# A change to a kernel

A Trainium2 kernel in raw Bass. Each change is traced through the code before it is run; then its result is given, and at the end why.

## The inputs

From the reference program:

~~~python
D_MODEL = 1024
BATCH = 1
SEQ = 512
DEPTH = 1
CHUNK = 64
EPS = 1e-6
POOL_WINDOWS = (2, 4, 8, 16)
POOL_WIDTH = D_MODEL
POOL_GROUP = POOL_WIDTH // len(POOL_WINDOWS)
LRU_WIDTH = D_MODEL
LRU_BLOCKS = 16
LRU_BLOCK = LRU_WIDTH // LRU_BLOCKS
CONV_WIDTH = 4
LRU_C = 8.0
SB_HEADS = 8
SB_HEAD_DIM = 128
SB_WIDTH = SB_HEADS * SB_HEAD_DIM
Q_BLOCK = 128
N_BRANCH = 3
IN_COLS = POOL_WIDTH + LRU_WIDTH + 3 * SB_WIDTH + N_BRANCH * D_MODEL
D_FF = ((8 * D_MODEL + 3 * 256 - 1) // (3 * 256)) * 256
DEPTH_2 = 2
ROPE_THETA = 10000.0
NORM_EPS = 1e-6
F32 = jnp.float32
SSM_HEAD_DIM = 64
SSM_HEADS = D_MODEL // SSM_HEAD_DIM
SSM_INNER = SSM_HEADS * SSM_HEAD_DIM
SSM_STATE = 128
SSM_GROUPS = 2
SSM_CONV_CH = SSM_INNER + 2 * SSM_GROUPS * SSM_STATE
DIFF_HEAD_DIM = 64
DIFF_HEADS = D_MODEL // (2 * DIFF_HEAD_DIM)
DIFF_WIDTH = DIFF_HEADS * 2 * DIFF_HEAD_DIM
EVEN_SIZES = (SSM_INNER, SSM_CONV_CH, SSM_HEADS, DIFF_WIDTH, DIFF_WIDTH, DIFF_WIDTH)
S5_WIDTH = D_MODEL // 2
def setup_inputs(seed=0):
    out = dict(first_inputs(seed))
    for name, value in second_inputs(seed + 1).items():
        if name != "x":
            out[name + "_2"] = value
    return out
def setup_inputs(seed=0):
    import zlib
    import numpy as np
    out = dict(_drawn_inputs(seed))
    spreads = {}
    factors = {'norm_mix': 2.905,
     'b_gate': 8.0,
     'b_rg': 8.0,
     'b_ig': 8.0,
     'q_norm': 8.0,
     'k_norm': 8.0,
     'norm_ffn': 3.538,
     'norm_mix_2': 6.0,
     'ev_conv_b_2': 21.839,
     'ev_d_skip_2': 200.0,
     'ev_gate_norm_2': 32.447,
     'ev_subln_2': 36.679,
     'od_lam_re_2': 64.0,
     'od_lam_im_2': 42.28,
     'od_log_step_2': 49.848,
     'od_b_re_2': 60.496,
     'od_b_im_2': 56.696,
     'od_c_re_2': 59.36,
     'od_c_im_2': 57.288,
     'od_d_skip_2': 49.288,
     'od_b_glu_2': 200.0,
     'od_q_norm_2': 47.436,
     'od_kv_norm_2': 47.797,
     'norm_ffn_2': 7.887,
     'norm_final_2': 191.746}
    for name, (base, spread) in spreads.items():
        noise = np.random.default_rng([zlib.crc32(name.encode()), seed]).standard_normal(out[name].shape)
        drawn = base * np.exp(spread * noise) if base else spread * noise
        out[name] = jnp.asarray(drawn.astype(out[name].dtype))
    for name, factor in factors.items():
        out[name] = (out[name] * factor).astype(out[name].dtype)
    return out
~~~

## The kernel

This version passes the check below. Parts that the changes do not touch are left out, as marked.

~~~python
from contextlib import ExitStack
from itertools import chain
import numpy as np
import concourse.bass as bass
from concourse import mybir
F32 = mybir.dt.float32
F32R = mybir.dt.float32r
I32 = mybir.dt.int32
ALU = mybir.AluOpType
ACT = mybir.ActivationFunctionType
AX = mybir.AxisListType
P = 128
S = 512
D = 1024
KT = D // P
ST = S // P
FF = 2816
FT = FF // P
# ... lines 19 to 22 left out
NS = 5
SLOT = 1024
# ... lines 25 to 51 left out
    tiles_of("qk_a") + tiles_of("v_a") + tiles_of("qk_b") + tiles_of("v_b")
# ... lines 53 to 63 left out
PARTS = {}
USE = {}
PSIZE, PSTART = [], []
# ... lines 67 to 77 left out
    PARTS[_name, _t] = _parts
    USE[_name, _t] = []
# ... lines 80 to 83 left out
PANELS, WEIGHT_FLOATS = len(PSIZE), _at
# ... lines 85 to 120 left out
NC_ = _at
# ... lines 122 to 127 left out
NM = _at
# ... lines 129 to 163 left out
NORMS = [("mix", 8, D), ("ffn1", 8, D), ("mix2", 8, D), ("gate", 8, D), ("ffn2", 8, D), ("mix3", 8, D),
         ("cq", 3, 384), ("ckv", 2, 256), ("ffn3", 8, D), ("final", 8, D)]
NORM, SQ_BASE, ADD_BASE = {}, {}, {}
_at = 0
for _i, (_name, _n, _w) in enumerate(NORMS):
    NORM[_name], SQ_BASE[_name], ADD_BASE[_name] = _i, _at, _at - _i
    _at += _n
BROAD = ("ffn1", "ffn2", "ffn3")
COLS = {n: i for i, n in enumerate(n for n, _, _ in NORMS if n not in BROAD)}
H_BASE = {n: KT * i for i, n in enumerate(("mix", "ffn1", "mix2", "ffn2", "mix3", "ffn3"))}
X_BASE = {n: KT * i for i, n in enumerate(("out1", "down1", "out2b", "down2", "out3b", "down3"))}
class Link:
    def __init__(self, eng, sem):
        self.eng, self.sem, self.count = eng, sem, 0
# ... lines 178 to 181 left out
def run(fill, n):
    for _ in range(n):
        if next(fill, fill) is fill:
            return
def steps_done(items, pattern, steps):
    ends, at = [], 0
# ... lines 188 to 190 left out
    done, at = {}, 0
# ... lines 192 to 198 left out
def build(nc, xt, weights, vectors, late, consts, masks, w_gates, positions, out):
    ctx = ExitStack()
    with ctx:
        def sb(name, shape, dt=F32):
            return ctx.enter_context(nc.sbuf_tensor(name, shape, dt))
        def sem(name):
            return ctx.enter_context(nc.semaphore(name))
        X = sb("X", [P, KT, S])
        at_w = nc.sbuf_base
        w_raw = sb("w_raw", [P, NS, SLOT])
        w_lo = nc.alloc_sbuf_tensor_at("w_lo", [P, NS, SLOT], F32R, offset=at_w)
        w_hi = sb("w_hi", [P, NS, SLOT], F32R)
        V_ = sb("V_", [P, NV])
        C_ = sb("C_", [P, NC_])
        CR = sb("CR", [P, NM], F32R)
        T = sb("T", [P, 4, S])
        ACC = sb("ACC", [P, S])[:]
        SQ = sb("SQ", [P, S])[:]
# ... lines 217 to 219 left out
        RT = cols[:, 0:4]
        RT2 = cols[:, 4:8]
        ROOT = cols[:, 8:12]
        RTG = cols[:, 16:20]
        at_h = nc.sbuf_base
        H32 = sb("H32", [P, 2, KT, S])
        H = nc.alloc_sbuf_tensor_at("H", [P, 2, KT, S], F32R, offset=at_h)
# ... lines 227 to 230 left out
        ps = ctx.enter_context(nc.psum_tensor("ps", [P, 8, S], F32))
        def vec(name, i=0, n=1):
            at = VCOL[name][0] + i
            return V_[:, at:at + n]
        def con(name, rows=slice(0, P)):
            at, n = CCOL[name]
            return C_[rows, at:at + n]
# ... lines 238 to 248 left out
        def area(at, *shape):
            n = int(np.prod(shape))
            assert at + n <= ARENA, (at, n)
            return shaped(A[:, at:at + n], shape)
        def rounded(at, n=S):
# ... lines 254 to 259 left out
        HX = (lambda k: H[:, 0, k, :]), (lambda k: H[:, 1, k, :])
# ... lines 261 to 265 left out
        MASKS32 = area(12288, NM)
# ... lines 267 to 287 left out
        GU = parts_at(0, FT * S)
# ... lines 289 to 342 left out
        def h_tile(i):
            return H32[:, i // 8, i % 8, :]
# ... lines 345 to 352 left out
        SINES = [[T[:, 0, :], T[:, 1, :]], [T[:, 2, :], T[:, 3, :]], [h_tile(0), h_tile(1)], [h_tile(2), h_tile(3)]]
        S5X = [h_tile(6), h_tile(7)]
        S5G = [h_tile(8), h_tile(9)]
# ... lines 356 to 361 stand in the diff
            return H32[:, pair % 2, 4 * a:4 * a + 4, :]
        def lvec(name, i=0, n=1):
            at = LCOL[name][0] + i
            return LATE_[:, at:at + n]
        DTN = small[:, 64:128].rearrange("p (t h) -> p t h", t=ST)
        CN = small[:, 128:192].rearrange("p (t h) -> p t h", t=ST)
        s5 = small[:, 64:256].rearrange("p (a b) -> p a b", a=12)
        s_xin = [sem(f"x_loaded{i}") for i in range(4)]
        s_vec, s_con, s_msk, s_late, s_gw, s_pos = (sem("vectors_loaded"), sem("consts_loaded"), sem("masks_loaded"), sem("late_loaded"),
                                             sem("gate_w_loaded"), sem("positions_loaded"))
        w_loaded = [sem(f"w_loaded{i}") for i in range(NS)]
        w_hi_ready = [sem(f"w_hi_ready{i}") for i in range(NS)]
        w_ready = [sem(f"w_ready{i}") for i in range(NS)]
        gemm_done = sem("gemm_done")
        bank_free = [sem(f"bank_free{i}") for i in range(5)]
        v_own, a_own = sem("v_own"), sem("a_own")
        s_sq, s_sqadd, s_acc, s_ncol, s_root, s_rt, s_nspread = (
# ... lines 379 to 385 stand in the diff
            sem("head_sq_ready"), sem("head_sum_ready"), sem("head_mean_ready"), sem("head_rms_ready"),
            sem("head_reciprocal_ready"), sem("head_spread"), sem("qk_ready"))
        s_v, s_vhalf = sem("v_ready"), sem("v_half_summed")
        s_z, s_zf, s_l, s_sp, s_aft, s_aftf, s_arg, s_w, s_o, s_of = (
            sem("z_ready"), sem("z_read"), sem("ln_ready"), sem("keep_ready"), sem("after_ready"),
            sem("after_read"), sem("arg_ready"), sem("w_ready"), sem("o_ready"), sem("o_read"))
# ... lines 392 to 419 left out
            sem("b_spread"), sem("c_spread"), sem("taps_ready"), sem("direct_ready"), sem("states_ready"))
        s_yc = sem("y_s5_ready")
        s_turn, s_gelu, s_regrouped, s_gs = sem("turns_ready"), sem("gelu_ready"), sem("s5_regrouped"), sem("s5_copied")
# ... lines 423 to 428 stand in the diff
        FILL_A = [(tile, 8) for tile in tiles_of("qk_b")] + [item for t in range(2) for item in ((("v_b_half", t), 8), (("v_b", t), 8))]
        PATTERN_A = (6,) * 11 + (7, 7, 6, 5, 5)
        DONE_A = steps_done(FILL_A, PATTERN_A, 16)
# ... lines 432 to 453 left out
        def _(sp):
            def panel(p):
                if p >= NS:
                    sp.wait_ge(gemm_done, p - NS + 1)
                src = weights[PSTART[p]:PSTART[p] + P * PSIZE[p]].rearrange("(p c) -> p c", p=P)
                sp.dma_start(w_raw[:, p % NS, 0:PSIZE[p]], src).then_inc(w_loaded[p % NS], 16)
            def x_part(i):
                sp.dma_start(X[:, 2 * i:2 * i + 2, :],
                             xt[2 * P * i:2 * P * i + 2 * P, :].rearrange("(k p) s -> p k s", p=P)
                             ).then_inc(s_xin[i], 16)
            panel(0)
# ... lines 465 to 477 stand in the diff
            state = {"lo": 0}
            def lo_to(end):
                for p in range(state["lo"], min(end, PANELS)):
                    n = PSIZE[p] // 2
                    pool.wait_ge(w_hi_ready[p % NS], p // NS + 1)
                    for c in (slice(0, n), slice(n, 2 * n)):
                        sub = nc.gpsimd.tensor_tensor(w_lo[:, p % NS, c], w_raw[:, p % NS, c],
                                                      w_hi[:, p % NS, c].bitcast(F32), ALU.subtract)
                    sub.then_inc(w_ready[p % NS], 1)
                state["lo"] = max(state["lo"], end)
            lo_to(last_panel("down2") + 3)
            pool.wait_ge(gemm_done, last_panel("down2") + 1)
# ... lines 490 to 492 left out
            lo_to(PANELS)
        @block.tensor
        def _(pe):
            mm_ = nc.tensor.matmul
            def units(tile, x, arrive=None):
                (bank, use), = USE[tile]
                kt = PARTS[tile][-1][1] + PARTS[tile][-1][2]
                if use:
                    pe.wait_ge(bank_free[bank], use)
                for p, k0, n in PARTS[tile]:
                    pe.wait_ge(w_ready[p % NS], p // NS + 1)
                    for k in range(k0, k0 + n):
                        if arrive:
                            pe.wait_ge(arrive[0], arrive[1] + k + 1)
                        c = slice(P * (k - k0), P * (k - k0) + P)
                        wh, wl, xh, xl = w_hi[:, p % NS, c], w_lo[:, p % NS, c], r(x[0](k)), r(x[1](k))
                        mm_(ps[:, bank, :], r(wh), xh, start=(k == 0), stop=False)
                        mm_(ps[:, bank, :], r(wh), xl, start=False, stop=False)
                        mm = mm_(ps[:, bank, :], r(wl), xh, start=False, stop=(k == kt - 1))
                        if k == k0 + n - 1:
                            mm.then_inc(gemm_done, 1)
                        yield
            def token_units(tile, x):
                kt = PARTS[tile][-1][1] + PARTS[tile][-1][2]
                for q in range(ST):
                    bank, use = USE[tile][q // 2]
                    if q % 2 == 0 and use:
                        pe.wait_ge(bank_free[bank], use)
                    o = ps[:, USE[tile][q // 2][0], 256 * (q % 2):256 * (q % 2) + 256]
                    for p, k0, n in PARTS[tile]:
                        pe.wait_ge(w_ready[p % NS], p // NS + 1)
                        for k in range(k0, k0 + n):
                            c = slice(256 * (k - k0), 256 * (k - k0) + 256)
                            wh, wl = w_hi[:, p % NS, c], w_lo[:, p % NS, c]
                            xh, xl = r(x[0](k)[:, P * q:P * q + P]), r(x[1](k)[:, P * q:P * q + P])
                            mm_(o, xh, r(wh), start=(k == 0), stop=False)
                            mm_(o, xh, r(wl), start=False, stop=False)
                            mm = mm_(o, xl, r(wh), start=False, stop=(k == kt - 1))
                            if tile[0] == "v_b" and q == 1 and k == kt - 1:
                                mm.then_inc(s_vhalf, 1)
                            if q == ST - 1 and k == k0 + n - 1:
                                mm.then_inc(gemm_done, 1)
                            if k % 2:
                                yield
            def tile(name, t, x, arrive=None):
                for _ in units((name, t), x, arrive):
                    pass
# ... lines 540 to 545 stand in the diff
                    mm = mm_(ps[:, bank, b:b + 1], ACC[:, P * b:P * b + P], con("ones")[:, 0:1], start=True, stop=True)
                mm.then_inc(s_ncol, 1)
            def norm_sums(n):
                pe.wait_ge(s_acc, NORM[n] + 1)
                pe.wait_ge(s_rr, NORM[n])
                mm_(ps[:, 7, :], con("ones"), ACC, start=True, stop=True).then_inc(s_nspread, 1)
            def norm_spread(n, bank=7, rt=RT):
                pe.wait_ge(s_rt, COLS[n] + 1)
                if NORM[n]:
                    pe.wait_ge(s_rr, NORM[n])
                for b in range(ST):
                    mm = mm_(ps[:, bank, P * b:P * b + P], rt[:, b:b + 1].to_broadcast([P, P]), con("ident"),
                             start=True, stop=True)
                mm.then_inc(s_nspread, 1)
            def head_sums(g):
# ... lines 561 to 563 left out
                for q in range(4):
                    mm = mm_(ps[32 * q:32 * q + 32, 4, :], con("ones")[:, 0:32], SQH[4 * (g % 2) + q],
                             start=True, stop=True)
                mm.then_inc(s_hnmm, 1)
            def head_spread(i):
                pe.wait_ge(s_hnr, i // 4 + 1)
                if i % 8:
                    pe.wait_ge(s_qk, i)
                else:
                    pe.wait_ge(s_hnq, i // 4 + 2)
# ... lines 574 to 582 stand in the diff
                if t == 5:
                    norm_spread("mix")
                    head_sums(0)
            fill = token_units(("v_a", 0), HX)
            run(fill, 5)
            head_sums(1)
            run(fill, 16)
            pe.wait_ge(s_cr, 1)
            fill = token_units(("v_a", 1), HX)
            for i in range(8):
                run(fill, 2)
                head_spread(i)
            run(fill, 16)
            def logits(c):
                n, j = c // 4, 3 - c % 4
                if c < 2:
                    pe.wait_ge(bank_free[2 + c], uses_through(2 + c, "v_a"))
# ... lines 600 to 603 left out
                mm_(ps[:, 2 + c % 2, 0:P], mask("ident"), mask("neg_keep"), start=False, stop=True).then_inc(s_z, 1)
# ... lines 605 to 654 left out
            def mix_units(t):
                pe.wait_ge(s_p, 2 * (t // 2) + 2)
                return units(("pool_mix", t), (lambda k: POOLED[0](t // 2 * 2 + k), lambda k: POOLED[1](t // 2 * 2 + k)))
            def fill_b():
                for t in range(8):
                    yield from units(("pool_in", t), HX)
                for t in range(8):
                    yield from units(("lru_in", t), HX)
                    yield from mix_units(t)
            attend(1, fill_b(), PATTERN_B)
            def gated(i, x, ready, between=None):
                for j in range(4):
                    tile(f"gate{i}", 2 * j, HX)
                    tile(f"gate{i}", 2 * j + 1, HX)
# ... lines 669 to 688 left out
            together("out1", (0, 1), OM, (s_mg, 0))
            for t in range(2, 8):
                tile("out1", t, OM)
            def ffn(k):
                norm = f"ffn{k}"
                together(f"up{k}", (0, 1), HX, (s_h, H_BASE[norm]))
                norm_sums(norm)
# ... lines 696 to 702 stand in the diff
            norm_cols("mix2")
            tile("dt", 0, HX)
            norm_spread("mix2")
            def turn_dt():
                pe.wait_ge(s_dt0, 1)
                for st in range(ST):
                    mm = nc.tensor.transpose(ps[:, 5, 16 * st:16 * st + 16], DT_RAW[0:16, P * st:P * st + P],
                                             con("ident", slice(0, 16))[:, 0:16])
                mm.then_inc(s_dtt, 1)
            def decay_sums():
                pe.wait_ge(s_dta, 1)
                pe.wait_ge(s_rr, NORM["mix2"] + 1)
# ... lines 715 to 722 left out
            for t in range(2, 12):
                tile("xbc", t, HX)
# ... lines 725 to 728 left out
            def turn_x(t):
# ... lines 730 to 734 left out
                for st in range(ST):
                    mm = nc.tensor.transpose(ps[:, 6 + t % 2, P * st:P * st + P],
                                             XB[:, t, CONV_PAD + P * st:CONV_PAD + P * st + P], con("ident"))
# ... lines 738 to 756 left out
            def rotate(i):
# ... lines 758 to 761 left out
                mm_(ps[:, 2, :], con("rot64"), QD[p][:, n, :], start=True, stop=True).then_inc(s_rot, 1)
# ... lines 763 to 791 left out
            for b in (2, 3):
                pe.wait_ge(bank_free[b], uses_through(b, "z"))
            pe.wait_ge(s_xtf, KT)
# ... lines 795 to 829 left out
            def value_sums(head):
# ... lines 831 to 834 left out
                else:
                    pe.wait_ge(s_rr, NORM["gate"] + 1)
# ... lines 837 to 918 left out
                    mm = nc.tensor.transpose(ps[:, 5 - b % 2, P * q:P * q + P], BW[:, n // 16, n % 16, :], con("ident"))
                mm.then_inc(s_s5t, 1)
            def regroup_in(m):
                pe.wait_ge(s_od, 7 + m)
                if m == 1:
                    pe.wait_ge(s_rr, NORM["ckv"] + 1)
# ... lines 925 to 960 left out
            def outputs_of(s):
# ... lines 962 to 967 left out
                else:
                    pe.wait_ge(bank_free[2], uses_through(2, "od_in"))
# ... lines 970 to 976 left out
            def rotate_mla(i):
# ... lines 978 to 980 left out
                else:
                    pe.wait_ge(s_od, 6)
                    pe.wait_ge(bank_free[3], uses_through(3, "od_in"))
# ... lines 984 to 1058 left out
            def fill_mla():
# ... lines 1060 to 1063 left out
                for t in range(4):
                    yield from units(("glu", t), YG)
                pe.wait_ge(s_yc, 4)
                for t in range(8):
                    yield from units(("out3a", t), YC)
            fill = fill_mla()
            mla_scores(1)
            for s in range(16):
                pair, i = divmod(s, 4)
                n = MLA_FILL[s]
                run(fill, n // 2)
# ... lines 1075 to 1086 left out
                for a in range(2):
                    bank, at = turned_bank(s, a)
                    for kb in range(i + 1):
                        mm = nc.tensor.transpose(ps[:, bank, at + P * kb:at + P * kb + P],
                                                 T[:, 2 * (s % 2) + a, P * kb:P * kb + P], con("ident"))
# ... lines 1092 to 1096 left out
                run(fill, n - n // 2)
                if i == 0 and pair:
                    mla_values(pair - 1)
            run(fill, 1000)
            mla_values(3)
            together("out3b", (0, 1), YD, (s_ym, 0))
# ... lines 1103 to 1110 stand in the diff
            A_ = nc.scalar.activation
            state = {"hi": 0}
            def hi_to(end):
                for p in range(state["hi"], min(end, PANELS)):
                    act.wait_ge(w_loaded[p % NS], 16 * (p // NS + 1))
                    nc.scalar.copy(w_hi[:, p % NS, 0:PSIZE[p]], w_raw[:, p % NS, 0:PSIZE[p]]
                                   ).then_inc(w_hi_ready[p % NS], 1)
                state["hi"] = max(state["hi"], end)
            def finished(name, t):
                hi_to(last_panel(name, t) + 4)
                act.wait_ge(gemm_done, last_panel(name, t) + 1)
            def square(n, k, src):
                if k == 0:
                    A_(ACC, src, ACT.Square).then_inc(s_sq, 1)
                else:
                    if ADD_BASE[n] + k > 1:
                        act.wait_ge(s_sqadd, ADD_BASE[n] + k - 1)
                    A_(SQ, src, ACT.Square).then_inc(s_sq, 1)
            def root_all(n):
                act.wait_ge(s_nspread, NORM[n] + 1)
                A_(R, ps[:, 7, :], ACT.Sqrt, bias=con("eps"), scale=1.0 / D).then_inc(s_root, 1)
# ... lines 1132 to 1152 stand in the diff
            def copy_qk(half, t):
                name = ("qk_a", "qk_b")[half]
                i, (bank, _) = 8 * half + t, USE[name, t][0]
                if i >= 8:
                    act.wait_ge(s_hnmm, i // 4 - 1)
                A_(SQH[i % 8], ps[:, bank, :], ACT.Square).then_inc(s_hn, 1)
                nc.scalar.copy(QK[half][t], ps[:, bank, :]).then_inc(bank_free[bank], 1)
            def head_roots(g):
                act.wait_ge(s_hnq, g + 1)
                link(A_(HM[g % 2], HM[g % 2], ACT.Ln, bias=con("eps"), scale=1.0 / P))
                A_(HM[g % 2], HM[g % 2], ACT.Exp, scale=-0.5).then_inc(s_hnrms, 1)
            def copy_rows(tile, dst, ready, rms=True, rows=range(ST)):
                for q in rows:
                    bank = USE[tile][q // 2][0]
                    link(A_(dst(q), ps[:, bank, 256 * (q % 2):256 * (q % 2) + 256], ACT.Copy,
                            scale=RT[:, q:q + 1] if rms else 1.0))
                    if q % 2:
                        act.sem_inc(bank_free[bank], 1)
                if ready:
                    act.sem_inc(ready, 1)
            for t in range(8):
                finished("qk_a", t)
                copy_qk(0, t)
                if t == 3:
                    root("mix")
            nc.scalar.preload_act_table_set("natural_log_exp_and_others")
            hi_to(last_panel("v_a", 0) + 3)
            head_roots(0)
            head_roots(1)
            act.wait_ge(s_rt, 1)
# ... lines 1183 to 1185 left out
            def log_terms(c):
# ... lines 1187 to 1191 left out
                link(A_(t, t, ACT.Exp, scale=-1.0))
                A_(t, t, ACT.Ln, bias=1.0).then_inc(s_l, 1)
# ... lines 1194 to 1234 left out
            def gate_sigmoid(i, t):
# ... lines 1236 to 1238 left out
                A_(T[:, q, :], T[:, q, :], ACT.Sigmoid, bias=vec("b_gate", 8 * i + t)).then_inc(s_sig, 1)
                hi_to(last_panel(f"gate{i}", t) + 5)
            def lru_acts(j, ahead):
                pair = ((2 * j, 0), (2 * j + 1, 1))
                hi_to(ahead)
                for t, q in pair:
# ... lines 1245 to 1247 left out
                    link(A_(T[:, 2 + q, :], ps[:, 4 + 2 * q, :], ACT.Sigmoid, bias=vec("b_rg", t)))
                    act.sem_inc(s_rgact, 1)
                    act.wait_ge(s_rg, 2 * t + 2)
                    link(A_(U[:, t, PAD:], ps[:, 5 + 2 * q, :], ACT.Sigmoid, bias=vec("b_ig", t)))
                    act.sem_inc(s_rgact, 1)
                hi_to(ahead + 1)
                for t, q in pair:
                    link(A_(LT[q], T[:, 2 + q, :], ACT.Exp, scale=small[:, 32 + t:33 + t]))
                for t, q in pair:
                    link(A_(T[:, 2 + q, :], T[:, 2 + q, :], ACT.Tanh, scale=small[:, 16 + t:17 + t]))
                for t, q in pair:
                    A_(T[:, 2 + q, :], T[:, 2 + q, :], ACT.Sqrt, scale=-1.0).then_inc(s_lsq, 1)
            hi_to(last_panel("gate0", 0) + 4)
            lru_acts(0, last_panel("gate0", 0) + 4)
            for i in range(3):
                for j in range(4):
# ... lines 1264 to 1267 left out
                    hi_to(last_panel(f"gate{i}", 2 * j + 1) + 7)
            x_squares("out1", "ffn1")
            def ffn(k, after, beside=None):
                norm = f"ffn{k}"
                hi_to(last_panel(f"up{k}", 1) + 4)
                root_all(norm)
                hi_to(last_panel(f"up{k}", 1) + 5)
                for j in range(FT):
                    hi_to(last_panel(f"up{k}", 2 * j) + 4)
                    act.wait_ge(s_upg, FT * (k - 1) + j + 1)
                    A_(T[:, j % 2, :], T[:, j % 2, :], ACT.Silu).then_inc(s_silu, 1)
# ... lines 1279 to 1285 stand in the diff
            act.wait_ge(s_par, 1)
            link(A_(small[:, 60:62], small[:, 60:62], ACT.Exp))
            act.sem_inc(s_parx, 1)
            hi_to(last_panel("xbc", 1) + 4)
            root("mix2")
            hi_to(last_panel("dt") + 4)
            def dt_exponential():
                act.wait_ge(s_dtt, 1)
                link(A_(DT_E, ps[:, 5, 0:64], ACT.Abs))
                A_(DT_E, DT_E, ACT.Exp, scale=-1.0).then_inc(s_dt1, 1)
# ... lines 1296 to 1305 left out
            for t in range(12):
# ... lines 1307 to 1314 left out
                hi_to(last_panel("xbc", t) + 4)
                act.wait_ge(s_cv, t + 1)
                A_(XB[:, t, CONV_PAD:], T[:, t % 2, :], ACT.Silu).then_inc(s_xs, 1)
                hi_to(last_panel("xbc", t) + 5)
# ... lines 1319 to 1322 left out
            for t in range(8):
                hi_to(last_panel("z", t) + 4)
# ... lines 1325 to 1327 left out
                if t == 3:
                    act.wait_ge(s_ang, 1)
                    link(A_(SIN, ANG, ACT.Sin))
                    A_(COS, ANG, ACT.Sin, scale=0.5).then_inc(s_sin, 1)
# ... lines 1332 to 1335 left out
            def copy_dqkv(tile):
# ... lines 1337 to 1348 left out
                if name == f"dqk{p}":
                    bank = USE[tile][0][0]
                    link(nc.scalar.copy(QD[p][:, t, :], ps[:, bank, :]))
                    act.sem_inc(bank_free[bank], 1)
# ... lines 1353 to 1356 left out
            for s in range(32):
# ... lines 1358 to 1361 left out
                for a in range(2):
                    act.wait_ge(s_seg, 2 * s + a + 1)
                    A_(T[:, 2 * (s % 2) + a, 0:w], ps[:, 4 + a, 0:w], ACT.Exp,
                       bias=CN[:, i, 2 * pair + a:2 * pair + a + 1]).then_inc(s_e, 1)
# ... lines 1366 to 1375 left out
            def exponentials(c):
# ... lines 1377 to 1380 left out
                for a in range(2):
                    b = 50 + 4 * (c % 2) + a
                    link(A_(EX[:, 2 * (c % 2) + a, 0:w], ps[:, 4 + a, 0:w], ACT.Exp,
                            scale=0.125, bias=small[:, b:b + 1], accum_out=small[:, b + 2:b + 3]))
# ... lines 1385 to 1395 left out
            def head_root(head):
                act.wait_ge(s_os, head + 1)
                link(A_(cols[:, 12:16], ps[:, 7, 0:4], ACT.Ln, bias=con("eps"), scale=1.0 / P))
                A_(cols[:, 12:16], cols[:, 12:16], ACT.Exp, scale=-0.5).then_inc(s_or, 1)
# ... lines 1400 to 1432 left out
            act.dma_start(POSM.bitcast(I32), positions.to_broadcast([P, S])).then_inc(s_pos, 16)
            def sines(s):
# ... lines 1435 to 1439 left out
                A_(cs, cs, ACT.Identity, scale=-2.0, bias=con("ones")[:, 0:1]).then_inc(s_tabx, 1)
# ... lines 1441 to 1461 left out
            def turns(s):
                for t in range(4 * s, 4 * s + 4):
                    turn = A_(TURNS[s][:, CH * (t % 4):CH * (t % 4) + CH], lvec("time", 0, CH), ACT.Copy,
                              scale=s5[:, 2, t:t + 1])
# ... lines 1466 to 1500 left out
            A_(COSM, ANGM, ACT.Sin, scale=0.5).then_inc(s_sin, 1)
# ... lines 1502 to 1508 left out
            def latent(name, t):
# ... lines 1510 to 1513 left out
                act.sem_inc(bank_free[bank], 1)
# ... lines 1515 to 1522 left out
            def halve(m):
                act.wait_ge(s_regrouped, 4 + m + 1)
                A_(in_time(GS[:, m, :]), by_tap(ps[:, 3, :]), ACT.Copy, scale=0.5).then_inc(s_gs, 1)
# ... lines 1526 to 1528 left out
            act.wait_ge(gemm_done, last_panel("od_in") + 1)
# ... lines 1530 to 1545 left out
            def mla_exponentials(s):
# ... lines 1547 to 1550 left out
                for a in range(2):
                    b = 50 + 4 * (s % 2) + a
                    link(A_(T[:, 2 * (s % 2) + a, 0:w], ps[:, score_banks(s)[a], 0:w], ACT.Exp, scale=96.0 ** -0.5,
                            bias=small[:, b:b + 1], accum_out=small[:, b + 2:b + 3]))
                    act.sem_inc(s_ex, 1)
            def beside_mla(s):
                for name, t in DONE_MLA.get(s, []):
                    hi_to(last_panel(name, t) + 5)
# ... lines 1559 to 1562 left out
                    if name == "glu":
                        bank = USE[name, t][0][0]
# ... lines 1565 to 1567 left out
                        link(A_(SG[t % 2], ps[:, bank, :], ACT.Tanh, scale=0.5, bias=HALF_B[:, t:t + 1]))
                        act.sem_inc(bank_free[bank], 1)
# ... lines 1570 to 1586 left out
                    bank, at = turned_bank(s, a)
                    copied = nc.scalar.copy(probs_mla(pair, a)[:, 0:i + 1, P * i:P * i + P],
                                            ps[:, bank, at:at + P * i + P].rearrange("p (k q) -> p k q", q=P))
                copied.then_inc(s_pt, 1)
# ... lines 1591 to 1597 stand in the diff
            v = nc.vector
            def done(name, t):
                dve.wait_ge(gemm_done, last_panel(name, t) + 1)
            def bank_of(name, t):
                return USE[name, t][0][0]
            def split(dst, k, src, s):
                hi, lo = dst[0](k), dst[1](k)
                link(v.tensor_copy(hi, src))
                link(v.tensor_tensor(lo, src, hi.bitcast(F32), ALU.subtract))
                dve.sem_inc(s, 1)
            def scaled(dst, k, src, gain, s):
                hi, lo = dst[0](k), dst[1](k)
                link(v.tensor_scalar(hi, src, gain, None, ALU.mult))
                link(v.scalar_tensor_tensor(lo, src, gain, hi.bitcast(F32), ALU.mult, ALU.subtract))
                dve.sem_inc(s, 1)
            def add_square(n, k):
                dve.wait_ge(s_sq, SQ_BASE[n] + k + 1)
                link(v.tensor_tensor(ACC, ACC, SQ, ALU.add))
                dve.sem_inc(s_sqadd, 1)
                if k == NORMS[NORM[n]][1] - 1:
                    dve.sem_inc(s_acc, 1)
            def rms(n, rt=RT):
                dve.wait_ge(s_root, NORM[n] + 1)
                link(v.reciprocal(rt, ROOT))
                dve.sem_inc(s_rt, 1)
            def copy_rms(n, dst=R, bank=7):
                dve.wait_ge(s_nspread, NORM[n] + 1)
                link(v.tensor_copy(dst, ps[:, bank, :]))
                dve.sem_inc(s_rr, 1)
            def scaled_out(name, t, dst):
                done(name, t)
# ... lines 1629 to 1636 stand in the diff
                    dve.sem_inc(bank_free[bank], 1)
                    dve.sem_inc(s_x, 1)
                    if gain:
                        scaled(HX, t, X[:, t, :], vec(*gain(t)), s_h)
                    if t:
                        add_square(n, t)
            def log1p_steps(out_, e, t, t2):
                link(v.tensor_scalar(t, e, 2.0, None, ALU.add))
                link(v.reciprocal(t, t))
# ... lines 1646 to 1655 left out
            def log1p(out_, e, t, t2):
                for _ in log1p_steps(out_, e, t, t2):
                    pass
# ... lines 1659 to 1665 stand in the diff
            link(v.memset(U[:, :, 0:PAD], 0.0))
            dve.wait_ge(s_small, 1)
            log1p(small[:, 16:24], small[:, 8:16], small[:, 32:40], small[:, 40:48])
            link(v.tensor_scalar(small[:, 0:8], vec("lru_lambda", 0, 8), -1.0, 0.0, ALU.mult, ALU.max))
# ... lines 1670 to 1672 left out
            link(v.tensor_scalar(small[:, 24:25], vec("q_norm"), float(P) ** -0.5, None, ALU.mult))
            rms("mix")
            dve.wait_ge(s_msk, 16)
            link(v.tensor_copy(CR[:], MASKS32))
            dve.sem_inc(s_cr, 1)
            dve.wait_ge(s_con, 16)
            copy_rms("mix")
# ... lines 1680 to 1688 left out
            def scale_head(i):
                half, t = divmod(i, 8)
                dve.wait_ge(s_hnb, i + 1)
                gain = small[:, 24:25] if t < 4 else vec("k_norm")
                link(v.scalar_tensor_tensor(QK[half][t], QK[half][t], gain, ps[:, 4, :], ALU.mult, ALU.mult))
# ... lines 1694 to 1765 left out
            def mixed(t):
# ... lines 1767 to 1769 left out
                dve.sem_inc(bank_free[bank], 1)
# ... lines 1771 to 1807 left out
            def gate_product(i, t):
# ... lines 1809 to 1814 left out
                dve.sem_inc(bank_free[bank], 1)
# ... lines 1816 to 1819 left out
            for t in range(KT):
# ... lines 1821 to 1840 left out
            add_to_x("out1", "ffn1", lambda k: ("norm_ffn", k))
            def ffn(k, after, gain, beside=None):
                norm = f"ffn{k}"
                dve.wait_ge(s_root, NORM[norm] + 1)
                link(v.reciprocal(R, R))
                dve.sem_inc(s_rr, 1)
                for j in range(FT):
                    q = j % 2
                    scaled_out(f"up{k}", 2 * j, T[:, q, :])
                    dve.sem_inc(s_upg, 1)
                    scaled_out(f"up{k}", 2 * j + 1, T[:, 2 + q, :])
                    dve.wait_ge(s_silu, FT * (k - 1) + j + 1)
                    link(v.tensor_tensor(T[:, 2 + q, :], T[:, 2 + q, :], T[:, q, :], ALU.mult))
# ... lines 1854 to 1860 stand in the diff
                link(v.tensor_tensor(l0, l0, V_[:, at + 128 * i + 64:at + 128 * i + 128], ALU.mult))
                link(v.tensor_reduce(small[:, 60 + i:61 + i], l0, AX.X, ALU.add))
            dve.sem_inc(s_par, 1)
            ffn(1, "mix2", lambda k: ("norm_mix_2", k))
            dve.wait_ge(s_parx, 1)
            link(v.tensor_tensor(small[:, 62:63], small[:, 61:62], small[:, 60:61], ALU.subtract))
            link(v.tensor_scalar(small[:, 62:63], small[:, 62:63], -LAM_INIT, None, ALU.add))
            link(v.tensor_scalar(small[:, 63:64], vec("subln"), 1.0 - LAM_INIT, None, ALU.mult))
            rms("mix2")
            copy_rms("mix2")
            def conv_tile(t):
# ... lines 1872 to 1874 left out
                link(v.tensor_scalar(o, XB[:, t, CONV_PAD:], vec("ev_conv_w", 36 + t), vec("ev_conv_b", t),
                                     ALU.mult, ALU.add))
                for k in (2, 1, 0):
                    at = CONV_PAD - 3 + k
                    link(v.scalar_tensor_tensor(o, XB[:, t, at:at + S], vec("ev_conv_w", 12 * k + t), o,
# ... lines 1880 to 1882 left out
            dve.wait_ge(s_con, 16)
            link(v.tensor_copy(RAMP[:, 0:P], con("upto")))
# ... lines 1885 to 1888 left out
            done("dt", 0)
            link(v.tensor_tensor(DT_RAW[0:16], ps[0:16, bank_of("dt", 0), :], R[0:16], ALU.mult))
            dve.sem_inc(bank_free[bank_of("dt", 0)], 1)
            link(v.tensor_scalar(DT_RAW[0:16], DT_RAW[0:16], vec("dt_bias")[0:16], None, ALU.add))
# ... lines 1893 to 1895 left out
            def step_sizes():
                dve.wait_ge(s_dt1, 1)
                for _ in log1p_steps(DT_L, DT_E, DT_T, DT_T2):
# ... lines 1899 to 1983 left out
            def split_y(pair):
                dve.wait_ge(s_sq, SQ_BASE["gate"] + pair + 1)
# ... lines 1986 to 2015 left out
            def add_gated(t):
# ... lines 2017 to 2019 left out
                dve.sem_inc(bank_free[bank], 1)
# ... lines 2021 to 2131 left out
            def fractions(s):
                link(v.tensor_scalar(WHOLES[s], TURNS[s], MAGIC, MAGIC, ALU.add, ALU.subtract))
                v.tensor_tensor(TURNS[s], TURNS[s], WHOLES[s], ALU.subtract).then_inc(s_tab, 1)
# ... lines 2135 to 2261 left out
            def add_s5(t):
                done("out3a", t)
                bank = bank_of("out3a", t)
                link(v.tensor_tensor(X[:, t, :], X[:, t, :], ps[:, bank, :], ALU.add))
                dve.sem_inc(bank_free[bank], 1)
# ... lines 2267 to 2273 left out
            run(last, 1)
            mla_maxima(1)
            for s in range(16):
# ... lines 2277 to 2280 left out
                link(v.reciprocal(small[:, b + 2:b + 4], small[:, b + 2:b + 4]))
# ... lines 2282 to 2292 left out
                if s == 0:
                    run(last, 1)
# ... lines 2295 to 2297 left out
                    split_gelu(0)
                    split_gelu(1)
            beside_mla(16)
# ... lines 2301 to 2311 stand in the diff
        k = a.shape[0]
        return np.stack([a.reshape(k, -1, P), b.reshape(k, -1, P)], axis=2).reshape(k, -1)
    def padded(w, heads, width, at, to=P):
        out = np.zeros((w.shape[0], heads, to), w.dtype)
# ... lines 2316 to 2323 left out
    dq = D + 1536 + 16
    matrix = {
        "pool_in": w_in[:, 0:D], "lru_in": w_in[:, D:2 * D],
        "pool_mix": np.concatenate(list(f["w_pool"][0]), axis=1),
        "out1": f["w_out"][0],
        "xbc": ev[:, D:D + 1536], "z": ev[:, 0:D], "dt": padded(ev[:, D + 1536:dq], 1, 16, 0),
        "out2a": f["ev_w_out_2"][0][:D], "out2b": f["ev_w_out_2"][0][D:],
# ... lines 2331 to 2334 left out
    for i in range(3):
        matrix[f"gate{i}"] = w_in[:, 5 * D + i * D:5 * D + (i + 1) * D]
        matrix[f"branch{i}"] = f["w_branch"][0, i]
    for h, n in enumerate("ab"):
        matrix[f"qk_{n}"] = np.concatenate([w_in[:, c + 512 * h:c + 512 * h + 512] for c in (2 * D, 3 * D)], axis=1)
        matrix[f"v_{n}"] = w_in[:, 4 * D + 512 * h:4 * D + 512 * h + 512]
    for h in range(4):
        matrix[f"dqk{h}"] = np.concatenate([ev[:, dq + i * D + 256 * h:dq + i * D + 256 * h + 256] for i in range(2)],
                                           axis=1)
        matrix[f"dv{h}"] = ev[:, dq + 2 * D + 256 * h:dq + 2 * D + 256 * h + 256]
    for k, (g, u, d) in enumerate([(f["w_ffn_gate"][0], f["w_ffn_up"][0], f["w_ffn_down"][0]),
                                   *[(f["ffn_gate_2"][i], f["ffn_up_2"][i], f["ffn_down_2"][i]) for i in range(2)]]):
        matrix[f"up{k + 1}"] = alternate(g, u)
        matrix[f"down{k + 1}"] = d
# ... lines 2349 to 2351 left out
        for p, k0, n in PARTS[name, t]:
            w = matrix[name][k0 * P:(k0 + n) * P, cols * t:cols * t + cols]
            weights[PSTART[p]:PSTART[p] + P * PSIZE[p]] = w.reshape(n, P, cols).transpose(1, 0, 2).reshape(-1)
    def tiles(a):
# ... lines 2356 to 2358 left out
        for at in (0, 32, 64):
# ... lines 2360 to 2366 left out
        "norm_mix": tiles(f["norm_mix"]), "b_gate": tiles(f["b_gate"]), "pool_scale": tiles(f["pool_scale"]),
# ... lines 2368 to 2376 left out
        "norm_final": tiles(f["norm_final_2"]),
# ... lines 2378 to 2397 left out
    consts, masks = constants()
# ... lines 2399 to 2415 left out
~~~

## The check

Each version is built for the chip and then run in the instruction-level simulator with its race detector on. The run must end, and the outputs must be finite and agree with the reference within bounds. A version can fail by a data race, a semaphore race, a deadlock, NaN or inf, wrong values, a read of memory that it has not written, or a refusal by the build. The simulator fills memory that was never written with NaN and refuses most reads of bytes that still belong to an earlier tile.

## Change 1, to the kernel above

~~~diff
--- before.py
+++ after.py
@@ -356,6 +356,8 @@
         S5H = [[h_tile(10 + 2 * i), h_tile(11 + 2 * i)] for i in range(2)]
         S5T = [h_tile(14), h_tile(15)]
         S5_BANKS = (4, 6)
+        LAST_BANKS = (USE["down3", 7][0][0], 4)
+        SPREAD_BANKS = (7, 5)
         def score_banks(s):
             return ((4, 5), (2, 7))[s % 2]
         def probs_mla(pair, a):
@@ -379,7 +381,7 @@
             sem("squares_ready"), sem("squares_added"), sem("square_sum_ready"), sem("token_sums_ready"),
             sem("root_ready"), sem("rms_ready"), sem("rms_spread"))
         s_rr = sem("rms_copied")
-        s_h, s_x = sem("h_ready"), sem("x_updated")
+        s_h, s_hhi, s_x = sem("h_ready"), sem("h_high_ready"), sem("x_updated")
         s_cr = sem("masks_ready")
         s_small, s_od = sem("small_ready"), sem("od_ready")
         s_hn, s_hnmm, s_hnq, s_hnrms, s_hnr, s_hnb, s_qk = (
@@ -423,6 +425,7 @@
         s_yg, s_gsig, s_ym, s_mq = sem("glu_in_ready"), sem("glu_gate_ready"), sem("y_odd_ready"), sem("latents_ready")
         s_vm, s_kn = sem("v_mla_ready"), sem("k_mla_ready")
         s_fin, s_out = sem("final_ready"), sem("out_stored")
+        s_fhalf = sem("last_half_ready")
         block = ctx.enter_context(nc.Block())
         def r(ap):
             return ap.bitcast(F32R)
@@ -465,13 +468,17 @@
             x_part(0)
             panel(1)
             x_part(1)
+            panel(2)
             x_part(2)
             x_part(3)
-            for p in range(2, PANELS):
+            for p in range(3, PANELS):
                 panel(p)
-            for k in range(KT):
-                sp.wait_ge(s_fin, k + 1)
-                sp.dma_start(out[P * k:P * k + P, :], area(S * k, S)).then_inc(s_out, 16)
+            for h in range(2):
+                c = slice(256 * h, 256 * h + 256)
+                for k in range(0, KT, 2):
+                    sp.wait_ge(s_fin, KT * h + k + 2)
+                    sp.dma_start(out[P * k:P * k + 2 * P, c].rearrange("(k p) s -> p k s", p=P), H32[:, 0, k:k + 2, c]
+                                 ).then_inc(s_out, 16)
             sp.wait_ge(s_out, 16 * KT)
         @block.gpsimd
         def _(pool):
@@ -540,6 +547,14 @@
             def together(name, ts, x, arrive):
                 for _ in zip(*[units((name, t), x, arrive) for t in ts]):
                     pass
+            def three_ahead(name, x, arrive):
+                a, b, c = [units((name, t), x, arrive) for t in range(3)]
+                for _ in range(4):
+                    next(a)
+                    next(b)
+                run(c, 4)
+                for _ in zip(a, b, c):
+                    pass
             def norm_cols(n, bank=6):
                 pe.wait_ge(s_acc, NORM[n] + 1)
                 for b in range(ST):
@@ -574,9 +589,9 @@
                 row = mask("head")[:, i % 4:i % 4 + 1].to_broadcast([P, P])
                 mm_(ps[:, 4, :], row, HR[0](i // 4), start=True, stop=False)
                 mm_(ps[:, 4, :], row, HR[1](i // 4), start=False, stop=True).then_inc(s_hnb, 1)
-            together("qk_a", (0, 1), HX, (s_h, H_BASE["mix"]))
+            three_ahead("qk_a", HX, (s_h, H_BASE["mix"]))
             pe.wait_ge(s_con, 16)
-            for t in range(2, 8):
+            for t in range(3, 8):
                 tile("qk_a", t, HX)
                 if t == 3:
                     norm_cols("mix")
@@ -696,7 +711,7 @@
                 for t in range(2, 2 * FT):
                     tile(f"up{k}", t, HX)
                 tile(f"down{k}", 0, GU, (s_gu, FT * (k - 1)))
-                for t in range(1, 8):
+                for t in range(1, 7 if k == 3 else 8):
                     tile(f"down{k}", t, GU)
             ffn(1)
             together("xbc", (0, 1), HX, (s_h, H_BASE["mix2"]))
@@ -1103,8 +1118,41 @@
             for t in range(2, 8):
                 tile("out3b", t, YD)
             ffn(3)
-            norm_cols("final")
-            norm_spread("final")
+            def final_cols(h):
+                pe.wait_ge(s_acc, NORM["final"] + h + 1)
+                for b in (2 * h, 2 * h + 1):
+                    mm = mm_(ps[:, 6, b:b + 1], ACC[:, P * b:P * b + P], con("ones")[:, 0:1], start=True, stop=True)
+                mm.then_inc(s_ncol, 1)
+            def final_spread(h):
+                pe.wait_ge(s_rt, COLS["final"] + h + 1)
+                if h == 0:
+                    pe.wait_ge(s_rr, NORM["final"])
+                for b in (2 * h, 2 * h + 1):
+                    mm = mm_(ps[:, SPREAD_BANKS[h], P * b:P * b + P], RT[:, b:b + 1].to_broadcast([P, P]), con("ident"),
+                             start=True, stop=True)
+                mm.then_inc(s_nspread, 1)
+            (_, use), = USE["down3", 7]
+            pe.wait_ge(bank_free[LAST_BANKS[0]], use)
+            for h in range(2):
+                c, o = slice(256 * h, 256 * h + 256), LAST_BANKS[h]
+                for p, k0, n in PARTS["down3", 7]:
+                    pe.wait_ge(w_ready[p % NS], p // NS + 1)
+                    for k in range(k0, k0 + n):
+                        if h == 1 and k == 9:
+                            final_cols(0)
+                        if h == 1 and k == 15:
+                            final_spread(0)
+                        at = slice(P * (k - k0), P * (k - k0) + P)
+                        wh, wl, xh, xl = w_hi[:, p % NS, at], w_lo[:, p % NS, at], r(GU[0](k)[:, c]), r(GU[1](k)[:, c])
+                        mm_(ps[:, o, c], r(wh), xh, start=(k == 0), stop=False)
+                        mm_(ps[:, o, c], r(wh), xl, start=False, stop=False)
+                        mm = mm_(ps[:, o, c], r(wl), xh, start=False, stop=(k == FT - 1))
+                        if h == 1 and k == k0 + n - 1:
+                            mm.then_inc(gemm_done, 1)
+                        if h == 0 and k == FT - 1:
+                            mm.then_inc(s_fhalf, 1)
+            final_cols(1)
+            final_spread(1)
         @block.scalar
         def _(act):
             link = Link(act, a_own)
@@ -1132,21 +1180,24 @@
             def root(n, bank=6):
                 act.wait_ge(s_ncol, COLS[n] + 1)
                 A_(ROOT, ps[:, bank, 0:4], ACT.Sqrt, bias=con("eps"), scale=1.0 / NORMS[NORM[n]][2]).then_inc(s_root, 1)
-            def x_squares(name, n):
-                for t in range(8):
+            def x_squares(name, n, tiles=8):
+                for t in range(tiles):
                     hi_to(last_panel(name, t) + 4)
                     act.wait_ge(s_x, X_BASE[name] + t + 1)
                     square(n, t, X[:, t, :])
             act.dma_start(V_[:], vectors).then_inc(s_vec, 16)
-            hi_to(2)
-            act.dma_start(C_[:], consts).then_inc(s_con, 16)
-            act.dma_start(MASKS32, masks).then_inc(s_msk, 16)
+            hi_to(1)
+            act.wait_ge(s_vec, 16)
+            for i in range(4):
+                act.wait_ge(s_xin[i], 16)
+                for k in (2 * i, 2 * i + 1):
+                    A_(HX[0](k), X[:, k, :], ACT.Copy, scale=vec("norm_mix", k)).then_inc(s_hhi, 1)
+                hi_to(i + 2)
+                if i == 0:
+                    act.dma_start(C_[:], consts).then_inc(s_con, 16)
+                    act.dma_start(MASKS32, masks).then_inc(s_msk, 16)
             for k in range(KT):
-                act.wait_ge(s_xin[k // 2], 16)
                 square("mix", k, X[:, k, :])
-                if k == 1:
-                    hi_to(NS)
-            act.wait_ge(s_vec, 16)
             link(A_(small[:, 0:8], vec("lru_lambda", 0, 8), ACT.Abs))
             A_(small[:, 8:16], small[:, 0:8], ACT.Exp, scale=-1.0).then_inc(s_small, 1)
             act.wait_ge(s_con, 16)
@@ -1279,7 +1330,7 @@
                     hi_to(last_panel(f"up{k}", 2 * j) + 7)
                     if beside:
                         beside(j)
-                x_squares(f"down{k}", after)
+                x_squares(f"down{k}", after, 7 if k == 3 else 8)
             act.dma_start(POS.bitcast(I32), positions.to_broadcast([P, S])).then_inc(s_pos, 16)
             ffn(1, "mix2")
             link(A_(small[:, 192:208], vec("a_log", 0, 16), ACT.Exp))
@@ -1591,7 +1642,15 @@
             beside_mla(15)
             x_squares("out3b", "ffn3")
             ffn(3, "final")
-            root("final")
+            for h in range(2):
+                c = slice(256 * h, 256 * h + 256)
+                act.wait_ge(s_x, X_BASE["down3"] + 7 + h + 1)
+                if h == 0:
+                    act.wait_ge(s_sqadd, ADD_BASE["final"] + 6)
+                A_(SQ[:, c], X[:, 7, c], ACT.Square).then_inc(s_sq, 1)
+                act.wait_ge(s_ncol, COLS["final"] + h + 1)
+                A_(ROOT[:, 2 * h:2 * h + 2], ps[:, 6, 2 * h:2 * h + 2], ACT.Sqrt, bias=con("eps"), scale=1.0 / D
+                   ).then_inc(s_root, 1)
         @block.vector
         def _(dve):
             link = Link(dve, v_own)
@@ -1629,8 +1688,8 @@
                 bank = bank_of(name, t)
                 link(v.tensor_tensor(dst, ps[:, bank, :], R, ALU.mult))
                 dve.sem_inc(bank_free[bank], 1)
-            def add_to_x(name, n, gain):
-                for t in range(8):
+            def add_to_x(name, n, gain, tiles=8):
+                for t in range(tiles):
                     done(name, t)
                     bank = bank_of(name, t)
                     link(v.tensor_tensor(X[:, t, :], X[:, t, :], ps[:, bank, :], ALU.add))
@@ -1659,7 +1718,10 @@
             dve.wait_ge(s_vec, 16)
             for k in range(KT):
                 dve.wait_ge(s_xin[k // 2], 16)
-                scaled(HX, k, X[:, k, :], vec("norm_mix", k), s_h)
+                dve.wait_ge(s_hhi, k + 1)
+                link(v.scalar_tensor_tensor(HX[1](k), X[:, k, :], vec("norm_mix", k), HX[0](k).bitcast(F32),
+                                            ALU.mult, ALU.subtract))
+                dve.sem_inc(s_h, 1)
             for k in range(1, KT):
                 add_square("mix", k)
             link(v.memset(UP[:, :, 0:PAD], 0.0))
@@ -1854,7 +1916,7 @@
                     split(GU, j, T[:, 2 + q, :], s_gu)
                     if beside and (j == 2 or j > 5):
                         run(beside, 1 if j < FT - 1 else 1000)
-                add_to_x(f"down{k}", after, gain)
+                add_to_x(f"down{k}", after, gain, 7 if k == 3 else 8)
             at = VCOL["lambdas"][0]
             for i in range(2):
                 l0 = V_[:, at + 128 * i:at + 128 * i + 64]
@@ -2301,11 +2363,37 @@
             mla_tile(3)
             add_to_x("out3b", "ffn3", lambda k: ("norm_ffn_2", 8 + k))
             ffn(3, "final", None)
-            rms("final")
-            dve.wait_ge(s_nspread, NORM["final"] + 1)
-            for k in range(KT):
-                v.scalar_tensor_tensor(area(S * k, S), X[:, k, :], vec("norm_final", k), ps[:, 7, :],
-                                       ALU.mult, ALU.mult).then_inc(s_fin, 1)
+            def halves(h):
+                return slice(256 * h, 256 * h + 256)
+            def last_x(h):
+                bank, c = LAST_BANKS[h], halves(h)
+                link(v.tensor_tensor(X[:, 7, c], X[:, 7, c], ps[:, bank, c], ALU.add))
+                dve.sem_inc(s_x, 1)
+            def last_square(h):
+                dve.wait_ge(s_sq, SQ_BASE["final"] + 7 + h + 1)
+                link(v.tensor_tensor(ACC[:, halves(h)], ACC[:, halves(h)], SQ[:, halves(h)], ALU.add))
+                dve.sem_inc(s_acc, 1)
+            def final_rms(h):
+                dve.wait_ge(s_root, NORM["final"] + h + 1)
+                link(v.reciprocal(RT[:, 2 * h:2 * h + 2], ROOT[:, 2 * h:2 * h + 2]))
+                dve.sem_inc(s_rt, 1)
+            def products(h, tiles):
+                dve.wait_ge(s_nspread, NORM["final"] + h + 1)
+                for k in tiles:
+                    v.scalar_tensor_tensor(H32[:, 0, k, halves(h)], X[:, k, halves(h)], vec("norm_final", k),
+                                           ps[:, SPREAD_BANKS[h], halves(h)], ALU.mult, ALU.mult).then_inc(s_fin, 1)
+            dve.wait_ge(s_fhalf, 1)
+            last_x(0)
+            last_square(0)
+            final_rms(0)
+            products(0, range(0, 5))
+            done("down3", 7)
+            last_x(1)
+            products(0, range(5, 7))
+            last_square(1)
+            products(0, range(7, 8))
+            final_rms(1)
+            products(1, range(KT))
 def pack(inputs):
     f = {n: np.asarray(a) for n, a in inputs.items()}
     def alternate(a, b):
~~~

### Trace

1. The hunks, in order.
- New `LAST_BANKS = (bank of down3 tile 7, 4)` and `SPREAD_BANKS = (7, 5)`.
- New semaphores `s_hhi` and `s_fhalf`.
- SP: `panel(2)` moves ahead of `x_part(2)`. The output goes out as 8 DMAs of `H32[:, 0, k:k+2, c]`, waiting on `s_fin`.
- PE: `three_ahead` interleaves qk_a tiles 0 to 2, and the tile loop starts at 3.
- PE: `ffn(3)` stops at down3 tile 6. Tile 7 runs in two column halves, with `final_cols` (bank 6) and `final_spread` (banks 7, 5).
- ACT: `x_squares` takes a count. ACT writes `HX[0](k)` and raises `s_hhi`. The squares of "mix" move later and lose their own `s_xin` waits. The final square and root run per half.
- DVE: `add_to_x` takes a count. The prologue writes only `HX[1](k)`. The final norm runs per half into `H32[:, 0]`.

2. SP at the start. `panel(2)` has p < NS = 5 and no wait. Panel 5 waits for `gemm_done` >= 1.

3. ACT at the start. `hi_to(1)` copies panel 0. Trip i = 0 waits `s_xin[0]`, writes HX[0](0..1), and `hi_to(2)` copies panel 1. Trip i = 3 ends with `hi_to(5)`, panels up to 4. All need only `w_loaded`, which SP raises without PE. The `s_vec` wait now precedes the first `vec("norm_mix", k)` read. All four `s_xin` waits precede the squares. A Copy with a pointer scale and an F32R destination from an F32 SBUF source is legal by the operand rules: 4-byte elements, SBUF, scale per partition.

4. DVE at the start. `dve.wait_ge(s_hhi, k + 1)` precedes the read of `HX[0](k)`. The increment sits on the ACT instruction itself. `s_h` rises after the linked low part, so PE's wait `s_h >= k + 1` covers both parts. `s_h` still counts 8, so `H_BASE` holds.

5. Can `three_ahead` block? A qk tile has 8 k-steps of 128 columns, which fits one 1024 slot, so tiles 0 to 2 need panels 0 to 2 if each is one panel. The lines building `PARTS` are left out. Even at two panels a tile, the order a0, b0, .., a3, b3, then c0..3 uses panels in an order that depends on those lines. With single panels: a, b run k = 0..3, c runs 0..3, and `zip` runs k = 4..7 as a, b, c. `gemm_done` then reaches 1, 2, 3 in panel order, matching `finished("qk_a", t)`. Do three open groups share a bank? The bank allocation is left out; `bank_free` has 5 entries and `uses_through(2, ...)`, `uses_through(3, ...)` show rotation over banks beyond 0 and 1. The printed lines show no clash.

6. Counts at the end. `NORM["final"]` = 9, `COLS["final"]` = 6, `SQ_BASE["final"]` = 8·6 + 3 + 2 + 8 = 61, `ADD_BASE["final"]` = 52.
- `s_x`: tiles 0..6 give base + 7; `last_x(0)` gives + 8, `last_x(1)` + 9. ACT waits + 8, then + 9.
- `s_sq`: 61 + 7 = 68 after tile 6; halves give 69, 70. `last_square` waits 69, 70.
- `s_sqadd`: k = 1..6 give 58. ACT waits 52 + 6 = 58 before overwriting `SQ[:, 0:256]`, and this also covers the second half.
- `s_acc`: `add_square` with k = 7 no longer runs, so the value stays 9; halves give 10, 11. `final_cols` waits 10, 11.
- `s_ncol` 7, 8; `s_root` 10, 11; `s_rt` 7, 8; `s_nspread` 10, 11. Each pair is raised and awaited in the same order by one engine.
- `s_fin`: products give 5, 7, 8 for half 0 in k order, then 9..16. SP waits 2, 4, 6, 8, 10, .., 16. `s_out` reaches 8 · 16 = 128 = `16 * KT`.

7. Deadlock in the tail? PE ends half 0 and raises `s_fhalf`. DVE has finished tile 6 (its `add_square` needs only ACT), runs `last_x(0)`; ACT squares; DVE adds; PE at h = 1, k = 9 runs `final_cols(0)`; ACT roots; DVE takes the reciprocal; PE at k = 15 spreads; DVE runs five products, then waits `gemm_done`, which PE raises at k = 21. FT = 22 k-steps at most 8 per panel is 3 panels, held through both halves within 5 slots. They are the last panels, so no later `panel(p)` needs those slots, and ACT's `hi_to(last_panel(name, 6) + 4)` already covers them. The chain closes.

8. PSUM banks in the tail. Half 0 writes bank `LAST_BANKS[0]` (0 to 4) after its `bank_free` wait. Half 1 writes bank 4 while DVE reads the first bank in `last_x(0)`. They collide only if tile 7's bank is 4; the allocation is left out, and bank 4 serves fixed uses such as `head_sums` and `S5_BANKS`. Is bank 4 free? Its last readers are in the MLA part: ACT exponentials, DVE maxima. PE has since waited `s_h` for ffn3 from DVE and `s_gu`, which follows `s_silu` from ACT, both later in those queues. Bank 5 closes by the same chain.

9. Bank 6. The Trainium skill, "PSUM — Partial Sum Buffer", states that two engines in one bank and quadrant collide even at different columns. ACT reads `ps[:, 6, 0:2]` in root 0; PE writes columns 2:4 in `final_cols(1)`. Root 0 raises `s_root` 10, DVE raises `s_rt` 7, PE waits that in `final_spread(0)`, earlier in its queue. Root 1 waits `s_ncol` 8. Both groups use `start=True, stop=True`, so clearing bits harms no open sum; the down group is open in bank 4, not 6 or 7.

10. Bank 7 against bank 5. DVE reads bank 7 in `products(0, ..)` up to k = 7; `final_spread(1)` writes bank 5, so there is no overlap. `final_spread(0)` waits `s_rr` >= 9, after the ffn3 reciprocal, which follows ACT's read of bank 7. Columns match: b = 2, 3 write 256:512, read as `halves(1)`.

11. SBUF hazards in the tail. `ACC[:, 0:256]` is read by PE while DVE later writes only 256:512. `RT[:, 2:4]` and `ROOT[:, 2:4]` are disjoint from half 0. `H32[:, 0]` was last read by PE in up3. `products(0, ..)` waits `s_nspread` 10, raised by a later matmul, and the Trainium skill, "TensorE: Matmul & The Clock Gate", states matmuls end in program order. `GU` lives in the arena, not in H. `X[:, 7, half]` is linked before `products(0, range(7, 8))` reads it. SP reads H32 under the name DVE wrote, both halves of all eight tiles. Each DMA moves 128 × 2 runs of 1 KiB.

12. Weighing. Every count matches its wait, and the chains close. The riskiest new accesses are PE's write to bank 6 in `final_cols(1)`, closed by `pe.wait_ge(s_rt, COLS["final"] + h + 1)` in `final_spread(0)`, and the unguarded write to bank 4, closed through `s_gu`. No fault follows from the printed lines, so the version is expected to pass.

Verdict before the run: it passes the check (chance of passing: 80 in 100).

### Result

The version passed the check. It also gave the right result on a Trainium2 chip.

## Why change 1 passed

A near version failed with a data race:

~~~text
PsumBankConflict: PSUM bank conflict (core 0): DVE READ(ps) and the earlier PE WRITE(ps) both use PSUM bank 3, partitions 0-31, and nothing orders them: the earlier instruction is PE instruction #10895 and engine DVE is only synchronized with PE instructions through #10876.
Prior Instruction I-14796 :  PE Matmult out=[dt.float32@ps_set+1792:[[4096, 128], [1, 256]]] in=[dt.float32r@split3072_4849_set+256:[[512, 128], [1, 256]], dt.float32r@w_hi_set+3840:[[5120, 128], [1, 128]]] start_tensor_calc=False stop_tensor_calc=False tile_size=(128, 128) tile_position=(0, 0) 
[cut]
~~~

From that version to this one:

~~~diff
--- before.py
+++ after.py
@@ -357,4 +357,6 @@
         S5T = [h_tile(14), h_tile(15)]
         S5_BANKS = (4, 6)
+        LAST_BANKS = (USE["down3", 7][0][0], 4)
+        SPREAD_BANKS = (7, 5)
         def score_banks(s):
             return ((4, 5), (2, 7))[s % 2]
@@ -1127,11 +1129,11 @@
                     pe.wait_ge(s_rr, NORM["final"])
                 for b in (2 * h, 2 * h + 1):
-                    mm = mm_(ps[:, 7, P * b:P * b + P], RT[:, b:b + 1].to_broadcast([P, P]), con("ident"),
+                    mm = mm_(ps[:, SPREAD_BANKS[h], P * b:P * b + P], RT[:, b:b + 1].to_broadcast([P, P]), con("ident"),
                              start=True, stop=True)
                 mm.then_inc(s_nspread, 1)
-            (bank, use), = USE["down3", 7]
-            pe.wait_ge(bank_free[bank], use)
+            (_, use), = USE["down3", 7]
+            pe.wait_ge(bank_free[LAST_BANKS[0]], use)
             for h in range(2):
-                c = slice(256 * h, 256 * h + 256)
+                c, o = slice(256 * h, 256 * h + 256), LAST_BANKS[h]
                 for p, k0, n in PARTS["down3", 7]:
                     pe.wait_ge(w_ready[p % NS], p // NS + 1)
@@ -1143,7 +1145,7 @@
                         at = slice(P * (k - k0), P * (k - k0) + P)
                         wh, wl, xh, xl = w_hi[:, p % NS, at], w_lo[:, p % NS, at], r(GU[0](k)[:, c]), r(GU[1](k)[:, c])
-                        mm_(ps[:, bank, c], r(wh), xh, start=(k == 0), stop=False)
-                        mm_(ps[:, bank, c], r(wh), xl, start=False, stop=False)
-                        mm = mm_(ps[:, bank, c], r(wl), xh, start=False, stop=(k == FT - 1))
+                        mm_(ps[:, o, c], r(wh), xh, start=(k == 0), stop=False)
+                        mm_(ps[:, o, c], r(wh), xl, start=False, stop=False)
+                        mm = mm_(ps[:, o, c], r(wl), xh, start=False, stop=(k == FT - 1))
                         if h == 1 and k == k0 + n - 1:
                             mm.then_inc(gemm_done, 1)
@@ -2365,5 +2367,5 @@
                 return slice(256 * h, 256 * h + 256)
             def last_x(h):
-                bank, c = bank_of("down3", 7), halves(h)
+                bank, c = LAST_BANKS[h], halves(h)
                 link(v.tensor_tensor(X[:, 7, c], X[:, 7, c], ps[:, bank, c], ALU.add))
                 dve.sem_inc(s_x, 1)
@@ -2380,5 +2382,5 @@
                 for k in tiles:
                     v.scalar_tensor_tensor(H32[:, 0, k, halves(h)], X[:, k, halves(h)], vec("norm_final", k),
-                                           ps[:, 7, halves(h)], ALU.mult, ALU.mult).then_inc(s_fin, 1)
+                                           ps[:, SPREAD_BANKS[h], halves(h)], ALU.mult, ALU.mult).then_inc(s_fin, 1)
             dve.wait_ge(s_fhalf, 1)
             last_x(0)
~~~

The riskiest place is the last tile of `down3`, which PE computes in two column halves while DVE already consumes the first. `last_x(0)` waits only on `s_fhalf`, raised at the end of half 0, so it is not ordered against the matmuls of half 1 that PE issues before `final_cols(0)` at k = 9. `LAST_BANKS = (USE["down3", 7][0][0], 4)` keeps it right: half 1 writes `ps[:, o, c]` in bank 4, while `last_x(0)` reads the tile's own bank.

The rule comes from the Trainium skill, "PSUM — Partial Sum Buffer": two engines in one bank and quadrant collide even at disjoint columns. The message agrees.

In the near version both halves wrote `ps[:, bank, c]`. The message names bank 3 and a matmul at offset 1792 = 3 · 512 + 256, 256 columns wide: half 1. DVE was synchronized only through #10876, the matmul is #10895. The `w_hi` offset 3840 = 3 · 1024 + 6 · 128 and the 3072 = 6 · 512 in the other operand's name put the matmul at k = 6 of half 1. The two numbers are 19 = 6 · 3 + 1 apart, so #10876 is the last matmul of half 0, the one that raises `s_fhalf`. The DVE read is cut from the message, but the only printed DVE read of that bank after the `s_fhalf` wait and before the next wait on PE is `last_x(0)`.

`SPREAD_BANKS = (7, 5)` puts the two spreads in different banks: `final_spread(1)` waits `s_rt` >= 8, raised after the last `products(0, ..)` is issued. A version that lacks only that line was not run. The near version was not shown on a chip.

The trace in hindsight. Step 8 decided it, by separating half 1 in bank 4 from the DVE read in `last_x(0)`; step 10 took banks 7 and 5.

Steps 5 and 8 rested on left-out lines, `PARTS` and `USE`. The message settles step 8: tile 7's bank was 3 in the near version, so not 4. The pass settles step 5 for the run: the three interleaved `qk_a` tiles neither blocked nor raised a bank conflict. Step 3 closed the F32R Copy on general operand rules and step 11 took the place of `GU` from a partly unprinted definition; the build and both runs accept them.

To carry over. When a PSUM tile is split into column halves so that DVE reads the first half while PE still writes the second, check that the halves sit in different banks, or that every PE write to that bank is ordered before or after the read; disjoint columns do not suffice.
